# A change to a kernel

A Trainium2 kernel in Tile. Each change is traced through the code before it is run; then its result is given, and at the end why.

## The inputs

From the reference program:

~~~python
D_MODEL = 1024
BATCH = 1
SEQ = 1024
DEPTH = 1
MIX_WIDTH = D_MODEL
HEAD_DIM = 64
N_HEADS = (MIX_WIDTH // 2) // HEAD_DIM
N_KV_HEADS = 2
ATTN_WIDTH = N_HEADS * HEAD_DIM
KV_WIDTH = N_KV_HEADS * HEAD_DIM
CONV_CH = MIX_WIDTH - ATTN_WIDTH
CONV_GROUPS = CONV_CH // HEAD_DIM
CONV_W = 31
IN_WIDTH = ATTN_WIDTH + 2 * KV_WIDTH + 2 * CONV_CH
Q_BLOCK = 128
GRID_W = 64
ROPE_THETA = 10000.0
ROPE_AXIS_DIM = HEAD_DIM // 2
N_KEYS = 128
N_EXPERTS = N_KEYS * N_KEYS
PEER_HEADS = 8
PEER_DQ = 256
PEER_TOPK = 16
TOKEN_CHUNK = 128
EPS = 1e-6
kernel_name = "hybrid_conv_gqa_peer_encoder"
_drawn_inputs = setup_inputs
def setup_inputs(seed: int = 0) -> dict:
    key = jax.random.key(seed)
    ks = jax.random.split(key, 16)
    f32 = jnp.float32
    nrm = lambda k, shp, sc: jax.random.normal(k, shp, f32) * sc
    return {
        "x": nrm(ks[0], (BATCH, SEQ, D_MODEL), 1.0),
        "norm1_g": 1.0 + nrm(ks[1], (D_MODEL,), 0.02),
        "w_in": nrm(ks[2], (D_MODEL, IN_WIDTH), D_MODEL ** -0.5),
        "q_norm_g": 1.0 + nrm(ks[3], (HEAD_DIM,), 0.02),
        "k_norm_g": 1.0 + nrm(ks[4], (HEAD_DIM,), 0.02),
        "conv_dw": nrm(ks[5], (CONV_W, 1, CONV_CH), CONV_W ** -0.5),
        "conv_b": nrm(ks[6], (CONV_CH,), 0.01),
        "conv_ln_g": 1.0 + nrm(ks[7], (CONV_CH,), 0.02),
        "conv_ln_b": nrm(ks[8], (CONV_CH,), 0.01),
        "w_out": nrm(ks[9], (MIX_WIDTH, D_MODEL), MIX_WIDTH ** -0.5),
        "norm2_g": 1.0 + nrm(ks[10], (D_MODEL,), 0.02),
        "peer_wq": nrm(ks[11], (D_MODEL, PEER_HEADS * PEER_DQ), D_MODEL ** -0.5),
        "peer_keys": nrm(ks[12], (2, N_KEYS, PEER_DQ // 2), (PEER_DQ // 2) ** -0.5),
        "peer_u": nrm(ks[13], (N_EXPERTS, D_MODEL), D_MODEL ** -0.5),
        "peer_v": nrm(ks[14], (N_EXPERTS, D_MODEL), 0.3),
        "final_g": 1.0 + nrm(ks[15], (D_MODEL,), 0.02),
    }
def setup_inputs(seed=0):
    import zlib
    import numpy as np
    out = dict(_drawn_inputs(seed))
    spreads = {}
    factors = {'norm1_g': 3.265,
     'q_norm_g': 8.0,
     'k_norm_g': 8.0,
     'conv_b': 14.269,
     'conv_ln_g': 11.79,
     'conv_ln_b': 23.676,
     'norm2_g': 9.994,
     'final_g': 8.215}
    for name, (base, spread) in spreads.items():
        noise = np.random.default_rng([zlib.crc32(name.encode()), seed]).standard_normal(out[name].shape)
        drawn = base * np.exp(spread * noise) if base else spread * noise
        out[name] = __import__('jax').numpy.asarray(drawn.astype(out[name].dtype))
    for name, factor in factors.items():
        out[name] = (out[name] * factor).astype(out[name].dtype)
    return out
~~~

## The kernel

This version passes the check below. Parts that the changes do not touch are left out, as marked.

~~~python
from contextlib import ExitStack
import numpy as np
import concourse.bass as bass
import concourse.tile as tile
from concourse import mybir
import concourse._compat as _compat
def _warn_once_fixed(msg, *args, **kwargs):
    kwargs.pop("level", None)
_compat.warn_once_per_call_stack = _warn_once_fixed
_compat.log.warn_once_per_call_stack = _warn_once_fixed
try:
    import concourse.bass as _b
# ... lines 13 to 22 left out
AX = mybir.AxisListType
# ... lines 24 to 26 left out
P = 128
D = 1024
T = 1024
NT = T // P
DC = D // P
NH = 8
HD = 64
# ... lines 34 to 65 left out
def peer_block(tc, I, out, dbg=None):
    nc = tc.nc
    ctx = ExitStack()
    V, A, G, PE, SY = nc.vector, nc.scalar, nc.gpsimd, nc.tensor, nc.sync
    def f(ap):
        return ap.bitcast(F32)
    def bc(ap, n, axis):
        s = list(ap.shape)
        return ap.unsqueeze(axis).to_broadcast(s[:axis] + [n] + s[axis:])
# ... lines 75 to 77 left out
    def chain(*gens):
        for g_ in gens:
            yield from g_
    const = ctx.enter_context(tc.tile_pool(name="const", bufs=1))
    small = ctx.enter_context(tc.tile_pool(name="small", bufs=4))
# ... lines 83 to 89 left out
    def rpow(dst, src, n, scale):
        m = small.tile([P, 16], F32, name="rp")
        G.tensor_scalar(m[:, :n], src, scale, EPS, op0=ALU.mult, op1=ALU.add)
        G.tensor_tensor(dst, m[:, :n], mhalf[:, :n], op=ALU.pow)
    def rms_scale(src, junk):
        ss = small.tile([P, 1], F32, name="ss")
        A.activation(junk, src, AF.Square, accum_out=ss[:])
        rs = small.tile([P, 1], F32, name="rs")
        rpow(rs[:], ss[:], 1, 1.0 / D)
        return rs
    def split(hi, lo, src, hi_eng=A, lo_eng=V):
        if hi_eng is A:
# ... lines 102 to 109 left out
    with ExitStack() as fr:
# ... lines 111 to 122 left out
        def taps_v(c, n=T):
            V.tensor_scalar(y[c][:, :n], hp[c][:, 0:n], cw[:, c, 0:1], cvec[:, 0, c:c + 1], op0=ALU.mult, op1=ALU.add)
            yield
            for w in range(1, CW):
                V.scalar_tensor_tensor(y[c][:, :n], hp[c][:, w:w + n], cw[:, c, w:w + 1], y[c][:, :n],
                                       op0=ALU.mult, op1=ALU.add)
                if n == T or w % 2 == 0:
                    yield
        def taps_p(c, h0=0):
            A.activation(y[c][:, h0:], hp[c][:, h0:T], AF.Identity, bias=cvec[:, 0, c:c + 1], scale=cw[:, c, 0:1])
            yield
            for w in range(1, CW):
                for o in range(h0, T, 512):
                    m = cm_.tile([P, 512], F32, name="cm", tag="cm", bufs=2)
                    A.activation(m[:], hp[c][:, w + o:w + o + 512], AF.Copy, scale=cw[:, c, w:w + 1])
                    G.tensor_tensor(y[c][:, o:o + 512], y[c][:, o:o + 512], m[:], op=ALU.add)
                    yield
        class Steps:
            def __init__(self):
                self.q = []
            def add(self, gen):
                self.q.append(gen)
            def adv(self, n):
                while n > 0 and self.q:
                    if next(self.q[0], "end") == "end":
                        self.q.pop(0)
                    else:
                        n -= 1
        ct_v, ct_p = Steps(), Steps()
        with ExitStack() as st:
            a_ = st.enter_context(tc.tile_pool(name="A", bufs=1))
            ps = st.enter_context(tc.tile_pool(name="psA", bufs=2, space=PSUM))
# ... lines 155 to 177 left out
            ol = dict(i=0)
# ... lines 179 to 187 left out
            def prep_b(t):
                h = raws.pop(("x", t))
# ... lines 190 to 198 left out
            def wsplit_ag(b, lo_eng=V):
                raw = raws.pop(("ag", b))
# ... lines 201 to 204 left out
            def wsplit_q(kind, j, lo_eng):
                raw = raws.pop((kind, j))
# ... lines 207 to 221 left out
            def ag_mul(c, th):
                pa, sg = PA.pop((c, th))
# ... lines 224 to 251 left out
            def norm1(t, src, nh, tag):
                sq = a_.tile([P, nh * HD], F32, name="sq", tag=tag, bufs=RH if tag == "h" else 3)
                A.activation(sq[:], src, AF.Square)
                ss = small.tile([P, 10], F32, name="ss10")
                V.tensor_reduce(ss[:, :nh], sq[:].rearrange("p (h d) -> p h d", d=HD), axis=AX.X, op=ALU.add)
                rs10 = small.tile([P, 10], F32, name="rs10")
                rpow(rs10[:, :nh], ss[:, :nh], nh, 1.0 / HD)
                NQ[t, nh] = rs10
            def norm2(t, src, nh, tag, dst):
                rs10 = NQ.pop((t, nh))
# ... lines 262 to 271 left out
                G.tensor_tensor(dst, n[:], t2[:], op=ALU.add)
# ... lines 273 to 276 left out
            def k2(t):
                kr = a_.tile([P, 2, HD], F32, name="kr", tag="kr", bufs=3)
                norm2(t, PK.pop(t)[:, 0:128], 2, "nk", kr[:])
                KR[t] = kr
            def k3(t):
                kr = KR.pop(t)
# ... lines 283 to 292 left out
            def q2(t):
                norm2(t, PQ.pop(t)[:], 8, "h", Q[:, t, :].rearrange("p (h d) -> p h d", d=HD))
                RP.pop(t)
# ... lines 296 to 321 left out
            ag_sg(3, 0)
            prep_a(6)
            prep_b(5)
            prep_a(7)
            prep_b(6)
            prep_b(7)
            ag_mul(3, 0)
            V.tensor_scalar(gq[:, 0:2, :], gq[:, 0:2, :], HD ** -0.5, None, op0=ALU.mult)
            ag_mm(3, 1, 1)
            wsplit_ag(4, G)
            ag_mm(3, 1, 0)
            ag_sg(3, 1)
            wsplit_ag(0, G)
            ag_mul(3, 1)
            WAG.pop(3), WAG.pop(7)
            ct_v.add(taps_v(3))
            for c in (0, 1):
                for th in range(2):
                    for k in (1, 0):
                        ag_mm(c, th, k)
                        if c == 0 and th == 1:
                            wsplit_ag(1 + 4 * k)
                        if c == 1 and th == 0:
                            wsplit_q("kv", 1 - k, (V, G)[k])
                        if c == 1 and th == 1:
                            wsplit_q("q", 1 - k, (V, G)[k])
                        ct_v.adv(1)
                        if k == 0:
                            ag_sg(c, th)
                            ag_mul(c, th)
                        ct_v.adv(CV1 - 1)
                        ct_p.adv(CP1 - th)
                WAG.pop(c), WAG.pop(c + 4)
                (ct_p if c == 0 else ct_v).add((taps_p if c == 0 else taps_v)(c))
            def kew(t):
                rope_w(t, 2)
                k1(t)
                k2(t)
                RP.pop(t)
            def qew(t):
                rope_w(t, 0)
                q1(t)
                ct_v.adv(CV2)
                q2(t)
                ct_p.adv(CP2)
            rope_ld(0)
            for t in range(NT):
                kv_mm(t)
                if t > 0:
                    kew(t - 1)
                if t < NT - 1:
                    rope_ld(t + 1)
                if t > 2:
                    k3(t - 3)
                if t == 1:
                    wsplit_q("q", 2, V)
                if t == 4:
                    wsplit_q("q", 3, V)
            for t in range(NT):
                q_mm(t)
                if t == 0:
                    kew(NT - 1)
                    k3(NT - 3)
                if t == 1:
                    k3(NT - 2)
                    k3(NT - 1)
                rope_ld(t)
                if t == 2:
                    wsplit_ag(6, V)
                if t == 4:
                    wsplit_ag(2, V)
                if t > 0:
                    qew(t - 1)
            for th in range(2):
                for k in (1, 0):
                    ag_mm(2, th, k)
                    if th == 0 and k == 1:
                        qew(NT - 1)
                    if k == 0:
                        ag_sg(2, th)
# ... lines 402 to 409 stand in the diff
        xp = ctx.enter_context(tc.tile_pool(name="xp", bufs=1, side=RIGHT))
        X = xp.tile([P, NT, D], F32, name="X")
        with ExitStack() as st:
            b_ = st.enter_context(tc.tile_pool(name="B", bufs=1))
            ps = st.enter_context(tc.tile_pool(name="psB", bufs=1, space=PSUM))
            st.enter_context(tc.manual_schedule())
            alt = dict(on=False)
            def side_bank(name):
                return ps.tile([P, 512], F32, name=name, tag="x", bufs=1)
            def layernorm_steps():
                avg = b_.tile([P, P], F32, name="avg")
                V.memset(avg[:], 1.0 / 512)
                vv = small.tile([P, NT], F32, name="vv")
                for th in range(2):
                    s_ = slice(th * 512, th * 512 + 512)
                    yield "p"
                    pm = side_bank("pm")
                    for c in range(NCT):
                        PE.matmul(pm[:], avg[:], y[c][:, s_], start=c == 0, stop=c == NCT - 1)
                    sqs = []
                    for c in range(NCT):
                        yield "c" if c % 2 == 0 else "q"
                        V.tensor_tensor(y[c][:, s_], y[c][:, s_], pm[:], op=ALU.subtract)
                        q_ = cv.tile([P, 512], F32, name="csq", tag="hp", bufs=4)
                        A.activation(q_[:], y[c][:, s_], AF.Square)
                        sqs.append(q_)
                    yield "p"
                    pv = side_bank("pv")
                    for t4 in range(4):
                        for c in range(NCT):
                            PE.matmul(pv[:, 2 * t4:2 * t4 + 2], sqs[c][:, t4 * P:(t4 + 1) * P], ones[:, 0:2],
                                      start=c == 0, stop=c == NCT - 1)
                    yield "c"
                    V.tensor_copy(vv[:, th * 4:th * 4 + 4], pv[:, 0:8].rearrange("p (a b) -> p a b", b=2)[:, :, 0])
                rv = small.tile([P, NT], F32, name="rv")
                rpow(rv[:], vv[:], NT, 1.0 / 512)
                for th in range(2):
                    s_ = slice(th * 512, th * 512 + 512)
                    yield "c"
                    dgs = []
                    for t4 in range(4):
                        dg = b_.tile([P, P], F32, name="dg", tag="dg", bufs=4)
                        V.tensor_scalar(dg[:], ident[:], rv[:, th * 4 + t4:th * 4 + t4 + 1], None, op0=ALU.mult)
                        dgs.append(dg)
                    yield "p"
                    pr = side_bank("pr")
                    for t4 in range(4):
                        PE.matmul(pr[:, t4 * P:(t4 + 1) * P], ones[:], dgs[t4][:], start=True, stop=True)
                    for c in range(NCT):
                        yield "c" if c % 2 == 0 else "q"
                        V.tensor_tensor(y[c][:, s_], y[c][:, s_], pr[:], op=ALU.mult)
                for th in range(2):
                    s_ = slice(th * 512, th * 512 + 512)
                    yield "c"
                    for c in range(NCT):
                        A.activation(y[c][:, s_], y[c][:, s_], AF.Silu, bias=cvec[:, 2, c:c + 1], scale=cvec[:, 1, c:c + 1])
            WO = {}
            def wo_load(c):
                raw = b_.tile([P, D], F32, name="woraw", tag="woraw", bufs=1)
                SY.dma_start(raw[:], I["w_out"][c])
                WO[c] = raw
            def wo_split(c, hl, lo_eng=G):
                split(hl[0], hl[1], WO[c][:], lo_eng=lo_eng)
                WO[c] = hl
            def outproj(t, src):
                mT = [b_.tile([P, 4, P], F32R, name=f"mT{p}", tag=f"mT{p}", bufs=2) for p in range(2)]
                if src is None:
                    c0 = 4
                    for c in range(NCT):
                        if c % 2 == 0:
                            yield "q"
                        split(mT[0][:, c, :], mT[1][:, c, :], y[c][:, t * P:(t + 1) * P])
                else:
                    c0 = 0
                    yield "p"
                    pt = ps.tile([P, 4, P], F32, name="pmT", tag="x", bufs=1)
                    for j in range(4):
                        PE.transpose(pt[:, j, :], src[:, j * P:(j + 1) * P], ident[:])
                    yield "c"
                    split(mT[0][:], mT[1][:], pt[:])
                def mms(po, n0, cs):
                    for c in cs:
                        mm3(po, mT[0][:, c, :], mT[1][:, c, :], WO[c0 + c][0][:, n0:n0 + 512], WO[c0 + c][1][:, n0:n0 + 512],
                            c == 0, c == 3)
                if alt["on"]:
                    yield "p"
                    po = ps.tile([P, D], F32, name="pwo", tag="S", bufs=2)
                    mms(po[:, 0:512], 0, range(4))
                    mms(po[:, 512:], 512, range(4))
                    yield "c"
                    V.tensor_tensor(X[:, t, :], X[:, t, :], po[:], op=ALU.add)
                    return
                for n0 in (0, 512):
                    yield "p"
                    po = ps.tile([P, 512], F32, name="pwo", tag="x", bufs=1)
                    mms(po[:], n0, (0, 1))
                    yield "p"
                    mms(po[:], n0, (2, 3))
                    yield "c"
                    V.tensor_tensor(X[:, t, n0:n0 + 512], X[:, t, n0:n0 + 512], po[:], op=ALU.add)
            def wo_conv(cs):
                for c in cs:
                    yield "q"
                    wo_load(c)
                    yield "q"
                    if c < 6:
                        wo_split(c, [cv.tile([P, D], F32R, name=f"wo{c}{p}", tag="hp", bufs=4)[:] for p in range(2)])
                    else:
                        wo_split(c, [PT[p][:, c - 6].rearrange("p a b -> p (a b)") for p in range(2)], lo_eng=V)
            units = [(t, h) for t in range(NT) for h in range(NH)]
            NU = len(units)
            QD, qT, Pm_, mo_, sums_, S_ = {}, {}, {}, {}, {}, {}
            pend = []
            convq = []
            side = dict(gen=None, need=None, started=False)
            def slot(s):
                if side["gen"] is None:
                    if not pend and not convq:
                        return
                    side["gen"] = (pend or convq).pop(0)
                    side["need"] = next(side["gen"])
                if side["need"] == s:
                    side["need"] = next(side["gen"], None)
                    if side["need"] is None:
                        side["gen"] = None
            def qd_copy(g):
                t, h = units[4 * g]
                qd = b_.tile([P, 4, 2, HD], F32, name="qd", tag="qd", bufs=1)
                A.copy(qd[:], bc(Q[:, t, h * HD:(h + 4) * HD].rearrange("p (h d) -> p h d", d=HD), 2, 2))
                QD[g] = qd
            def qt_make(g):
                qd = QD.pop(g)
                pt = ps.tile([P, 4, P], F32, name="ptq", tag="pt", bufs=2)
                for j in range(4):
                    PE.transpose(pt[:, j, :], qd[:, j].rearrange("p a b -> p (a b)"), ident[:])
                qh = b_.tile([P, 4, P], F32R, name="qh", tag="qh", bufs=2)
                ql = b_.tile([P, 4, P], F32R, name="ql", tag="ql", bufs=2)
                split(qh[:], ql[:], pt[:])
                qT[g] = (qh, ql)
            def s_mm(u):
                t, h = units[u]
                kv = h // (NH // 2)
                qh, ql = qT[u // 4]
                S = ps.tile([P, T], F32, name="S", tag="S", bufs=2)
                for n0 in (0, 512):
# ... lines 555 to 567 stand in the diff
            PT = [b_.tile([P, 4, NT, P], F32R, name=f"PT{p}") for p in range(2)]
            def p_tr(u):
                Pm = Pm_.pop(u)
                for q4 in range(2):
                    pt = ps.tile([P, 4, P], F32, name="ptP", tag="pt", bufs=2)
                    for j in range(4):
                        PE.transpose(pt[:, j, :], Pm[:, (q4 * 4 + j) * P:(q4 * 4 + j + 1) * P], ident[:])
                    split(PT[0][:, u % 4, q4 * 4:q4 * 4 + 4, :], PT[1][:, u % 4, q4 * 4:q4 * 4 + 4, :], pt[:])
            OT = {}
            def pv(u):
                t, h = units[u]
                kv = h // (NH // 2)
                op = ps.tile([P, 2 * P + P], F32, name="ot", tag="op", bufs=1)
                ot = op[:, :2 * P].rearrange("p (a q) -> p a q", a=2)
                for kt in range(NT):
                    for p in range(2):
                        PE.matmul(ot, VV[:, kt, kv].rearrange("p a d -> p (a d)"), PT[p][:, u % 4:u % 4 + 2, kt, :],
                                  start=kt == 0 and p == 0, stop=kt == NT - 1 and p == 1)
                os_ = b_.tile([P, 2, P], F32, name="os", tag="os", bufs=2)
                A.copy(os_[:], ot)
                OT[u] = (op, os_)
            def pfold(u):
                t, h = units[u]
                op, os_ = OT.pop(u)
                if h == 0:
                    mo_[t] = b_.tile([P, NH, HD], F32, name="mo", tag="mo", bufs=2)
                fo = op[:, 2 * P:].rearrange("p (h d) -> p h d", d=HD)
                for j in range(2):
                    PE.matmul(fo[:, j, :], os_[:, j, :], fold[:], start=True, stop=True)
                rz = small.tile([P, 2], F32, name="rz")
                V.reciprocal(rz[:], sums_[t][:, h:h + 2])
                V.tensor_tensor(mo_[t][:, h:h + 2, :], fo, bc(rz[:], HD, 2), op=ALU.mult)
                if h == NH - 2:
                    mo = mo_.pop(t)
                    if dbg is not None and "att" in dbg:
                        SY.dma_start(dbg["att"][t], mo[:].rearrange("p a b -> p (a b)"))
                    pend.append(outproj(t, mo[:].rearrange("p a b -> p (a b)")))
            wo_load(0)
            for t in range(NT):
                SY.dma_start(X[:, t, :], I["x"][t * P:(t + 1) * P, :])
            qd_copy(0)
# ... lines 609 to 620 stand in the diff
                if u + 2 < NU:
                    s_mm(u + 2)
                if u % 4 == 1 and 4 * g < NU and (u + 3) // 4 == g:
                    qt_make(g)
                if u % 2 == 0 and 0 < u <= NU:
                    pv(u - 2)
                slot("p")
                if u % 2 == 1 and 1 < u <= NU + 1:
# ... lines 629 to 635 stand in the diff
                        wo_load(u + 1)
                ct_v.adv(1)
                if not ct_v.q and not ct_p.q and not side["started"]:
                    side["started"] = True
                    convq += [layernorm_steps(), wo_conv((4, 5))]
                slot("q")
            alt["on"] = True
            ct_v.adv(1000)
            ct_p.adv(1000)
            if not side["started"]:
                convq += [layernorm_steps(), wo_conv((4, 5))]
            convq += [wo_conv((6, 7))] + [outproj(t, None) for t in range(NT)]
            while side["gen"] is not None or pend or convq:
                for s in "cpq":
                    slot(s)
            if dbg is not None and "y" in dbg:
                for c in range(NCT):
                    SY.dma_start(dbg["y"][c], y[c][:])
    if dbg is not None and "x2" in dbg:
        SY.dma_start(dbg["x2"].rearrange("(t p) d -> p t d", p=P), X[:])
    if dbg is not None and dbg.get("stop") == "front":
        for t in range(NT):
            SY.dma_start(out[t * P:(t + 1) * P, :], X[:, t, :])
        ctx.close()
        return
    ND = NT - NG
    TD = ND * P
    SD = dram.tile([NT, P, 2 * PH, NK], F32, name="SD")
    GD = dram.tile([max(TD // TB, 1), P, NK, TB], F32, name="GD")
    HDm = dram.tile([K0, P, TD], F32, name="HDm")
    HND = dram.tile([max(NG, 1), P, D], F32, name="HND")
    gp = ctx.enter_context(tc.tile_pool(name="gp", bufs=1))
    h_ = ExitStack()
    hp_ = h_.enter_context(tc.tile_pool(name="hnp", bufs=1))
    HN = [hp_.tile([P, DC, TD], F32R, name=f"HN{p}") for p in range(2)]
    u_ = ExitStack()
    tk = u_.enter_context(tc.tile_pool(name="tk", bufs=1))
    up = u_.enter_context(tc.tile_pool(name="up", bufs=1))
    psu = u_.enter_context(tc.tile_pool(name="psU", bufs=1, space=PSUM))
    ge, gg = {}, {}
    iota = tk.tile([P, NK], F32, name="iota")
    SY.dma_start(iota[:], I["iota"])
    keys = up.tile([P, 2, NK], F32, name="keys")
    SY.dma_start(keys[:], I["keysT"])
    HG = [up.tile([P, DC, NG * P], F32R, name=f"HG{p}") for p in range(2)] if NG else None
    def hnorm(t, wp, g2):
        h = wp.tile([P, D], F32, name="hn", tag="hn", bufs=2)
        rs = rms_scale(X[:, t, :], h[:])
        V.scalar_tensor_tensor(h[:], X[:, t, :], rs[:], g2[:], op0=ALU.mult, op1=ALU.mult)
        if t < NG:
            A.dma_start(HND[t], h[:])
        if dbg is not None and "hn" in dbg:
            SY.dma_start(dbg["hn"][t * P:(t + 1) * P, :], h[:])
        dst, o = (HG, t * P) if t < NG else (HN, (t - NG) * P)
        for q4 in range(2):
            pt = psu.tile([P, 4, P], F32, name="ptH", tag="g", bufs=2)
            for j in range(4):
                PE.transpose(pt[:, j, :], h[:, (q4 * 4 + j) * P:(q4 * 4 + j + 1) * P], ident[:])
            split(dst[0][:, q4 * 4:q4 * 4 + 4, o:o + P], dst[1][:, q4 * 4:q4 * 4 + 4, o:o + P], pt[:])
    with tc.tile_pool(name="wp", bufs=1) as wp:
        g2 = wp.tile([P, D], F32, name="g2")
        SY.dma_start(g2[:], row("norm2_g"))
        for t in (*range(NG, NT), *range(NG)):
            hnorm(t, wp, g2)
    gb = u_.enter_context(tc.tile_pool(name="gb", bufs=1))
    cuts = [(a, b) for a, b in (((0, 3), (3, ND - 3)) if ND in (5, 6) else [(a, min(4, ND - a)) for a in range(0, ND, 4)])]
    groups = [(HN, a, NG + a, b) for a, b in cuts] + ([(HG, 0, 0, NG)] if NG else [])
    blocks = [(g, blk) for g in groups for blk in range(2 * PH)]
    wst = {}
    def wload(b):
        if b < len(blocks):
            raw = up.tile([P, DC, P], F32, name="wqr", tag="raw", bufs=2)
            SY.dma_start(raw[:], I["peer_wq"][blocks[b][1]])
            wst["raw", b] = raw
    def wsplit(b):
        if b < len(blocks):
            hi = up.tile([P, DC, P], F32R, name="wqh", tag="uh", bufs=2)
            lo = up.tile([P, DC, P], F32R, name="wql", tag="ul", bufs=2)
            split(hi[:], lo[:], wst.pop(("raw", b))[:], lo_eng=G)
            wst["w", b] = (hi, lo)
    def wmat(b):
        (src, o, t0, n), blk = blocks[b]
        N = n * P
        hi, lo = wst.pop(("w", b))
        pq = psu.tile([P, 2, 512], F32, name="pqT", tag="h", bufs=2)
        for dc in range(DC):
            mm3(pq[:, 0, :N], hi[:, dc, :], lo[:, dc, :], src[0][:, dc, o * P:o * P + N],
                src[1][:, dc, o * P:o * P + N], dc == 0, dc == DC - 1)
        wst["pq", b] = pq
    def wevac(b):
        if 0 <= b < len(blocks):
            N = blocks[b][0][3] * P
            qt = up.tile([P, 512], F32, name="qt", tag="qt", bufs=2)
            A.copy(qt[:, :N], wst.pop(("pq", b))[:, 0, :N])
            wst["qt", b] = qt
    def wscore(b):
        if 0 <= b < len(blocks):
            (src, o, t0, n), blk = blocks[b]
            qt = wst.pop(("qt", b))
# ... lines 735 to 738 left out
    def wstore(b):
        if 0 <= b < len(blocks):
            (src, o, t0, n), blk = blocks[b]
            so = up.tile([P, 4, NK], F32, name="so", tag="so", bufs=1)
            A.copy(so[:, :n, :], wst.pop(("sp", b))[:, :n, :])
# ... lines 744 to 756 left out
    def topk1(t, hd):
# ... lines 758 to 761 left out
        s_ = SS.pop((t, hd))
        for half in range(2):
            top16(s_[:, half, :], NK, v[:, half, hd, :], ix[:, half, hd, :])
    def topk2(t):
        v, ix = VI.pop(t)
# ... lines 767 to 771 left out
        for (dst, src) in ((cs, v), (ci, xf)):
            o = 0
            a = 0
            while a < KK:
                b = a
                while b < KK and NB[b] == NB[a]:
                    b += 1
                na, nb = b - a, NB[a]
                G.tensor_tensor(dst[:, :, o:o + na * nb].rearrange("p h (a b) -> p h a b", a=na),
                                bc(src[:, 0, :, a:b], nb, 3), bc(src[:, 1, :, 0:nb], na, 2), op=ALU.add)
                o += na * nb
                a = b
        yield 0.4
        tv = tk.tile([P, PH, KK], F32, name="tv", tag="tv", bufs=1)
        pi = tk.tile([P, PH, KK], U32, name="pi", tag="pi", bufs=1)
        for hd in range(PH):
            top16(cs[:, hd, :], NCAND, tv[:, hd, :], pi[:, hd, :])
            if hd % 2:
                yield 1.2
# ... lines 791 to 804 left out
        yield 0.4
        for hd in range(PH):
            eq = eqs.pop(hd)
            V.scalar_tensor_tensor(eq[:], eq[:], 0.0, bc(ci[:, hd, :], KK, 1), op0=ALU.is_equal, op1=ALU.mult)
            V.tensor_reduce(e[:, hd, :], eq[:], axis=AX.X, op=ALU.add)
            diff(hd + 2)
            yield 1.8
        z = small.tile([P, PH], F32, name="z")
        V.tensor_reduce(z[:], d[:], axis=AX.X, op=ALU.add)
        rz = small.tile([P, PH], F32, name="rz2")
        V.reciprocal(rz[:], z[:])
        pool = gp if t < NG else tk
        g = pool.tile([P, PH * KK], F32, name=f"g{t}" if t < NG else "g", **({} if t < NG else dict(tag="g", bufs=1)))
        V.tensor_tensor(g[:].rearrange("p (h k) -> p h k", h=PH), d[:], bc(rz[:], KK, 2), op=ALU.mult)
        ei = pool.tile([P, PH * KK], I32, name=f"ei{t}" if t < NG else "ei", **({} if t < NG else dict(tag="ei", bufs=1)))
        V.tensor_copy(ei[:], e[:].rearrange("p h k -> p (h k)"))
        if dbg is not None and "e" in dbg:
# ... lines 822 to 838 left out
        yield 1.4
# ... lines 840 to 851 left out
    def gmat(g):
        o1, o2 = onehot.pop(g)
# ... lines 854 to 857 left out
    def gevac(g):
        pg = gps.pop(g)
# ... lines 860 to 864 left out
        if q == TB // 4 - 1:
            for k in range(2):
                A.dma_start(GD[b, :, k * 64:k * 64 + 64, :], gblk[b][k][:])
            gblk.pop(b)
    class Gather:
# ... lines 870 to 874 left out
        def issue(self):
            ph, t, k = self.seq[self.ni]
            r = rp.tile([P, D], F32, name="rows", tag="rows", bufs=NROW)
            G.indirect_dma_start(out=r[:], out_offset=None, in_=I["peer_v" if ph else "peer_u"],
                                 in_offset=bass.IndirectOffsetOnAxis(ap=ge[t][:, k:k + 1], axis=0))
            self.rows[self.ni] = r
            self.ni += 1
        def adv(self, n=1):
            for _ in range(n):
                if self.nc >= len(self.seq):
                    return
                while self.ni < len(self.seq) and self.ni < self.nc + NROW:
                    self.issue()
                ph, t, k = self.seq[self.nc]
                r = self.rows.pop(self.nc)
# ... lines 890 to 903 left out
                else:
                    V.scalar_tensor_tensor(X[:, t, :], r[:], self.aa[t][:, k:k + 1], X[:, t, :], op0=ALU.mult, op1=ALU.add)
# ... lines 906 to 915 left out
    def usplit(i, pool):
        raw = RAW.pop(("u", i))
# ... lines 918 to 921 left out
    def useg(i, hps, d0, d1):
# ... lines 923 to 928 left out
        if d1 == DC:
            UW.pop(i)
# ... lines 931 to 935 left out
    tilesA = list(range(NG, NG + ND_A))
    tilesB = list(range(NG + ND_A, NT))
# ... lines 938 to 943 left out
    ks = dict(i=0, gen=None, sl=0, b=0, credit=0.0)
    ones_ = [k for k in klist if k[0] == "1"]
    def kprefetch():
        n1 = sum(1 for k in klist[:ks["i"]] if k[0] == "1")
        while ks["sl"] < len(ones_) and ks["sl"] < n1 + 2 and (ks["b"] >= ones_[ks["sl"]][3] or ks["b"] >= len(blocks) + 4):
            sload(*ones_[ks["sl"]][1:3])
            ks["sl"] += 1
    def kstep():
        if ks["gen"] is not None:
            c = next(ks["gen"], None)
            if c is not None:
                return c
            ks["gen"] = None
# ... lines 957 to 970 left out
        ks["gen"] = topk2(k[1])
        return kstep()
    def kadv(us):
        ks["credit"] = min(ks["credit"] + us, 6.0)
        while ks["credit"] > 0:
            c = kstep()
            if c is None:
                return
            ks["credit"] -= c
    gs_ = dict(g=0)
# ... lines 981 to 999 left out
    with tc.manual_schedule():
# ... lines 1001 to 1019 left out
        ust = dict(i=0, seg=0, hps=None, prev=None)
# ... lines 1021 to 1023 left out
        def ustep():
# ... lines 1025 to 1031 left out
            if sg == 1 and ust["prev"] is not None:
# ... lines 1033 to 1044 left out
        while gs_["g"] < NGRP or gps or ust["i"] < K0:
# ... lines 1046 to 1054 left out
        while True:
            ks["credit"] = 1.0
            if kstep() is None:
                break
    u_.close()
    rp = ctx.enter_context(tc.tile_pool(name="rp", bufs=1, side=RIGHT))
    with ExitStack() as vs:
        vp = vs.enter_context(tc.tile_pool(name="vp", bufs=1))
        psv = vs.enter_context(tc.tile_pool(name="psV", bufs=1, space=PSUM))
        def final(t):
            o = rp.tile([P, D], F32, name="o", tag="rows", bufs=NROW)
            rs = rms_scale(X[:, t, :], o[:])
            V.scalar_tensor_tensor(o[:], X[:, t, :], rs[:], gf[:], op0=ALU.mult, op1=ALU.mult)
# ... lines 1068 to 1086 left out
        def vsplit(i):
            raw = RAW.pop(("v", i))
# ... lines 1089 to 1097 left out
        def amake(i, mid=lambda: None):
            ho = HO.pop(i)
# ... lines 1100 to 1118 left out
        def rotate(w, i):
            t, n = rot[w]
            todo = list(range(last[w] + 1, i + 1))
# ... lines 1122 to 1129 left out
            V.tensor_tensor(X[:, NG + t, n:n + 512], X[:, NG + t, n:n + 512], pr[:], op=ALU.add)
# ... lines 1131 to 1137 left out
        for i in range(NK):
# ... lines 1139 to 1145 left out
            if nx in HP:
                HO[nx] = gelu_(HP.pop(nx), vp)
# ... lines 1148 to 1171 left out
            CH.pop(i - WIN, None)
# ... lines 1173 to 1177 left out
        for j, (t, n) in enumerate(pers):
            V.tensor_tensor(X[:, NG + t, n:n + 512], X[:, NG + t, n:n + 512], acc[j][:], op=ALU.add)
# ... lines 1180 to 1185 left out
def host_arrays(inputs):
# ... lines 1187 to 1198 left out
    r["conv_vec"] = c(np.stack([i[n].reshape(NCT, P).T for n in ("conv_b", "conv_ln_g", "conv_ln_b")], axis=1))
# ... lines 1200 to 1214 left out
    S = np.concatenate([-sn, sn], -1).reshape(T, HD)
    r["rope"] = c(np.stack([C, S], axis=1).reshape(NT, P, 2, HD))
# ... lines 1217 to 1228 left out
~~~

## The check

Each version is built for the chip and then run in the instruction-level simulator with its race detector on. The run must end, and the outputs must be finite and agree with the reference within bounds. A version can fail by a data race, a semaphore race, a deadlock, NaN or inf, wrong values, a read of memory that it has not written, or a refusal by the build. The simulator fills memory that was never written with NaN and refuses most reads of bytes that still belong to an earlier tile. Tile gives a tile its slot at its first write; tiles of one tag take their slots in the order in which the code first writes them, while other ready work may be reordered; a deadlock over slots is found when the kernel is built. The race detector takes semaphore waits and drains, with what follows from them, as order. Queue order serves between TensorE's matmuls and transposes, except in the row-tile case below; on another engine it does not order a compute instruction's write after an earlier compute instruction's read, whatever the distance. It also counts as data races, when nothing orders them, two engines on one PSUM bank and 32-partition quadrant, reads included; two matmuls from different row tiles of one tiling mode into one bank and quadrant; and two Pool instructions in which different Q7 cores both read or both write the same 16 partitions, the cores being counted from each operand's start partition. A wait on an engine's compute instruction covers its earlier compute instructions. Most reads of SBUF or PSUM bytes last written under another tensor's name are refused, padding included.

## Change 1, to the kernel above

~~~diff
--- before.py
+++ after.py
@@ -402,8 +402,7 @@
                         ag_mul(2, th)
                     ct_v.adv(CV3)
                     ct_p.adv(CP3)
-            ct_v.add(taps_v(2, 512))
-            ct_p.add(taps_p(2, 512))
+            ct_v.add(taps_v(2))
         if dbg is not None and "hp" in dbg:
             for c in range(NCT):
                 SY.dma_start(dbg["hp"][c], hp[c][:])
@@ -555,13 +554,17 @@
                     PE.matmul(S[:, n0:n0 + 512], qh[:, h % 4, :], KP[:, kv, n0:n0 + 512], start=True, stop=False)
                     PE.matmul(S[:, n0:n0 + 512], ql[:, h % 4, :], KP[:, kv, n0:n0 + 512], start=False, stop=True)
                 S_[u] = S
+            MX = {}
+            def s_max(u):
+                mx = small.tile([P, 1], F32, name="mx")
+                V.tensor_reduce(mx[:], S_[u][:], axis=AX.X, op=ALU.max, negate=True)
+                MX[u] = mx
             def s_exp(u):
                 t, h = units[u]
                 S = S_.pop(u)
                 if h == 0:
                     sums_[t] = small.tile([P, NH], F32, name="sums")
-                mx = small.tile([P, 1], F32, name="mx")
-                V.tensor_reduce(mx[:], S[:], axis=AX.X, op=ALU.max, negate=True)
+                mx = MX.pop(u)
                 Pm = b_.tile([P, T], F32, name="Pm", tag="Pm", bufs=2)
                 A.activation(Pm[:], S[:], AF.Exp, bias=mx[:], accum_out=sums_[t][:, h:h + 1])
                 Pm_[u] = Pm
@@ -609,12 +612,15 @@
             qt_make(0)
             s_mm(0)
             s_mm(1)
+            s_max(0)
             s_exp(0)
-            s_exp(1)
+            s_max(1)
             for u in range(NU + 4):
                 slot("c")
                 if u < NU:
                     p_tr(u)
+                if u + 1 < NU:
+                    s_exp(u + 1)
                 g = (u + 4) // 4
                 if u % 4 == 0 and 4 * g < NU:
                     qd_copy(g)
@@ -629,7 +635,7 @@
                     pfold(u - 3)
                 ct_p.adv(AP1)
                 if u + 2 < NU:
-                    s_exp(u + 2)
+                    s_max(u + 2)
                 if u < 4:
                     wo_split(u, [b_.tile([P, D], F32R, name=f"wo{u}{p}", tag="wo", bufs=8)[:] for p in range(2)])
                     if u + 1 < 4:
~~~

### Trace

**Step 1. The hunks.**
- Hunk 1: `taps_v(2, 512)` on VectorE and `taps_p(2, 512)` on ScalarE/Pool become one `taps_v(2)`. It touches `y[2]`, `hp[2]`, tag `cm`, and the lengths of the `ct_v` and `ct_p` queues.
- Hunk 2: `s_exp` is cut in two. `s_max(u)` reduces `S_[u]` into `mx` (pool `small`, four slots) and stores it in `MX`; `s_exp(u)` pops `S_[u]` and `MX[u]`.
- Hunk 3: the prologue becomes max 0, exp 0, max 1; `s_exp(u + 1)` is put after `p_tr(u)`.
- Hunk 4: `s_exp(u + 2)` at the end of a trip becomes `s_max(u + 2)`.

**Step 2. Does `taps_v(2)` cover all of `y[2]` and stay inside `hp[2]`?**
With n = T = 1024 the first instruction writes `y[c][:, :1024]` from `hp[c][:, 0:1024]`. The last, w = 30, reads columns 30 to 1053. The removed pair read up to `w + o + 512` = 30 + 512 + 512 = 1054, the same bound. Columns 512 to 1023 of `y[2]`, formerly set by the ScalarE `AF.Identity` instruction, are now set by the `V.tensor_scalar` before any accumulation reads them. The bias and the 31 taps are the same. The operands are SBUF tensors with [P, 1] scalars, and the same generator serves channel chunks 1 and 3. Nothing is left unwritten.

**Step 3. Do the queues drain before `y` is used?**
`taps_v` at n = T has 1 + 30 = 31 yields; at 512 it had 1 + 15 = 16. The queue `ct_v` holds chunks 3, 1 and 2, so 93 steps in place of 78. The values of CV1 to CV3 are left out. Could layernorm start early? It is appended in the loop only under `not ct_v.q and not ct_p.q`, and a generator leaves `q` only when `next` gives "end", by which time w = 30 has been issued. The main loop makes 68 trips with `ct_v.adv(1)`. If steps remain, `ct_v.adv(1000)` and `ct_p.adv(1000)` finish them, and `if not side["started"]` appends layernorm and `wo_conv((4, 5))` afterwards. `wo_conv((6, 7))` and the `outproj(t, None)` units come later in the same list. Every start date is thus covered.

**Step 4. Can a late layernorm wait on `hp` slots for ever?**
`csq` takes tag `hp` with four slots, as do the `wo4`/`wo5` halves. The `hp` tiles' last tap readers are issued before layernorm is queued. Per half, four `csq` tiles are written, then read by the `pv` matmuls, before the next half's four. All releases stand earlier in code than the reuse. `ct_p` now holds just `taps_p(0)`, whose `cm` tiles are each consumed by the Pool add that follows at once; no waiter depended on the removed generator.

**Step 5. Does each `MX` and `S_` entry exist when popped?**
- Prologue: S0 and S1 are made; max 0; exp 0 pops both entries of 0; max 1 reads `S_[1]`.
- Trip 0: `p_tr(0)` pops Pm0; `s_exp(1)` pops S1 and MX1; `s_mm(2)`; `s_max(2)`.
- Trip 30: `p_tr(30)` uses Pm30 from trip 29; `s_exp(31)` uses max 31 from trip 29; `s_mm(32)`; `s_max(32)`.
- Trip 61: `s_exp(62)`, then `s_mm(63)` and `s_max(63)`. Trip 62: `s_exp(63)`; 64 < 64 is false. Trip 63: `p_tr(63)` only.

Each unit has one max and one exp, in that order. No key is missing or left over.

**Step 6. PSUM slots of `S`, two of two banks each.**
`s_mm(u + 2)` takes the slot of S(u). Its last reader, `s_exp(u)`, is issued in trip u − 1 (or the prologue for 0), before `s_mm(u + 2)`. In trip 0, S2 takes S0's slot after exp 0; S1 is in the other slot and read by exp 1. So no first write waits on a release that stands later in code, which matters as the region is under `tc.manual_schedule()`. After the loop, `pwo` under tag `S` finds S62 and S63 with all their readers issued.

**Step 7. Can VectorE and ScalarE meet on one bank?**
The Trainium skill's PSUM page says two engines on one bank and quadrant collide, reads included. `s_max(u + 2)` on VectorE can overlap `s_exp(u + 1)` on ScalarE, but parity puts them in different slots, and S fills whole banks (1024 fp32 = 4 KiB = two banks). On the same S, the exp takes `bias=mx[:]`, written by the max, so it follows the max's completion. The matmul into the reused slot follows both readers through the tile's release. No shared-bank pair is left unordered.

**Step 8. `mx` and its slots.**
At the end of trip u the live ones are u + 2 alone, with u + 1 perhaps still read by ScalarE; four slots suffice. The write of mx(u + 4) over mx(u) is in trip u + 2, three trips after exp u is issued, and the slot's release carries the cross-engine wait. The VectorE page warns that draining does not make a written [P, 1] statistic visible; here the reader is on another engine and Tile's tracked dependency supplies the semaphore. `tensor_reduce` with `negate=True` is the same instruction on the same shapes.

**Step 9. `Pm`, two slots.**
Pm(u + 1) is first written after `p_tr(u)` in code. It takes the slot of Pm(u − 1), read by `p_tr(u − 1)` one trip earlier. In the prologue only Pm0 exists, and Pm1 takes the free slot in trip 0. Occupancy falls rather than rises.

**Step 10. Does `pfold` read sums not yet written?**
`pfold(u − 3)` runs for odd u and reads columns h and h + 1, of units u − 3 and u − 2. The later one, `s_exp(u − 2)`, is issued in trip u − 3. For u = 3: units 0 and 1, exp 1 in trip 0. `sums_[t]` is created when exp(8t) is issued, trip 8t − 1, and last read by `pfold(8t + 6)` in trip 8t + 9, when `sums_[t + 1]` (trip 8t + 7) is already live: two of four slots.

**Step 11. ScalarE order.**
`p_tr(u)` puts its `split` copies on ScalarE before exp(u + 1). Those copies wait for transposes of Pm(u), whose exp came a trip earlier. Exp(u + 1) waits for max u + 1, issued on VectorE at the end of trip u − 1. VectorE's lower halves of the split in trip u wait only on earlier work. Every wait points backwards in code, so no cycle forms. Lines left out between the shown ones are unchanged and are not judged.

**Step 12. Weighing.**
No fault emerged. The riskiest new access is `s_max(u + 2)` beside a possibly running `s_exp(u + 1)`, closed by `tag="S", bufs=2`, which puts them on different banks, with `mx = MX.pop(u)` as the exp's bias. The numbers keep the same sums and the same maxima. The forecast is a pass; residual doubt lies in the left-out lines.

Verdict before the run: it passes the check (chance of passing: 92 in 100).

### Result

The version deadlocked.

~~~text
DeadlockException: Deadlock detected!
Tile woraw_4765 (needed by I-4766, InstDMACopy from kernel.py::468) is waiting for a slot of tag 'woraw' (without tag= or offset=, a tile's tag is its name) of pool 'B' (bufs=1); all of that tag's slots are held by woraw_4759.
Tile mo_4484 (needed by I-4489, InstTensorTensor from kernel.py::602) is waiting for a slot of tag 'mo' (without tag= or offset=, a tile's tag is its name) of pool 'B' (bufs=2); all of that tag's slots are held by mo_3748, mo_4116.
Tile ot_4514 (needed by I-4515, InstMatmult from kernel.py::587) is waiting for a slot of tag 'op' of pool 'psB' (bufs=1); all of that tag's slots are held by ot_4428.
If the tiles on a line above must be live at the same time, raise bufs= for their tag or give some of them another tag.
  line 1231, in kernel: with tile.TileContext(nc) as tc:
~~~

## Trying a fix

`mo_4484` waits for `mo_3748` and `mo_4116`, which only `outproj` transposes free; the stalled `pfold` keeps `ot_4428`, hence `ot_4514`, and the queues behind it likely hold the split that frees `woraw_4759`. The change takes 31 steps off `ct_p`, so `layernorm_steps` likely starts earlier. It holds `side["gen"]` about 17 trips, and `slot` cannot serve `pend` meanwhile. `outproj(t, src)` is queued in trip 8t + 9 and mo(t + 2) is first written in trip 8t + 19: a window of ten. From the id distances the waiter is likely mo(7), in trip 59, before outproj(5), queued in trip 49. The start must fall after outproj(5), since no mo(8) follows outproj(6). A floor on `u` supplies this without a third `mo` slot's space.

~~~diff
--- before.py
+++ after.py
@@ -642,5 +642,5 @@
                         wo_load(u + 1)
                 ct_v.adv(1)
-                if not ct_v.q and not ct_p.q and not side["started"]:
+                if u >= NU - 8 and not ct_v.q and not ct_p.q and not side["started"]:
                     side["started"] = True
                     convq += [layernorm_steps(), wo_conv((4, 5))]
~~~

With the floor at trip 56, outproj(5) runs in trips 50 to 55, so mo(7) finds a free slot in trip 59. A layernorm begun then delays only outproj(6) and outproj(7), whose two `mo` tiles fit the two slots; the loop after the trips drains both. No tile or byte is added. What remains is a start date the unchanged kernel may not have used and faults hidden behind the deadlock; a pass is likely. Chance of passing: 88 in 100.

The patched version passed the check.

The run confirms that holding layernorm's start back to trip 56 clears the deadlock; the trip in which it started before is not shown, since the CV and CP constants are left out, and the patched version was not run on a chip. "The start must fall after outproj(5)" is too strong: letting a pending outproj go first inside layernorm would also do. The patch cures the fault for the check and gives up only an earlier layernorm beside attention.

## Why change 1 failed

The rule is that the readers of a slot's old tile must be issued before the slot's next first write where they would otherwise stand in a queue behind work that waits for that write. It comes from the check and `manual_schedule`, which keeps the code's order. `slot` serves `pend` first but never interrupts a running generator. Before the change these lines were the same; likely layernorm started where no later `mo` tile was due.

On a chip. The build stops while the instructions are being ordered, so no program exists and nothing reaches a chip.

The trace in hindsight. Step 3 asked only whether `y` was complete and closed with "Every start date is thus covered". It did not ask what a changed start date does to `pend`. Step 4 said "no waiter depended on the removed generator", yet `if not ct_v.q and not ct_p.q and not side["started"]` waits on exactly that queue. Step 11's "Every wait points backwards in code" is false for `mo`, which no step visited.

The printed code showed the danger. `taps_v(2)` is added after the last front-end `adv`, so at least 31 steps remain, and layernorm is queued in trip 31 or later, plus any backlog. Every queueing in trips 31 to 48 loses the race: from trip 49 on, outproj(5) is already in `pend` and goes first. The backlog rests on constants that are left out, so the exact trip cannot be fixed, but an open range of that size deserved a count of layernorm's yields against `bufs=2`. The patched version closes the range with a floor on `u`.

To carry over. When a change moves the start of a long side generator under a manual schedule, count the trips it holds the side slot, and compare them with how soon the main loop first writes a tile whose older slot only a queued generator releases.
